# A change to a kernel

A Trainium2 kernel in Tile for eight cores. Each change is traced through the code before it is run; then its result is given, and at the end why.

## The inputs

From the reference program:

~~~python
D_MODEL = 1024
BATCH = 1
SEQ = 2048
DEPTH = 1
MIX_WIDTH = D_MODEL
ATTN_HEAD_DIM = 64
ATTN_WIDTH = MIX_WIDTH // 2
ATTN_HEADS = ATTN_WIDTH // ATTN_HEAD_DIM
ATTN_KV_HEADS = ATTN_HEADS // 4
ATTN_KV_WIDTH = ATTN_KV_HEADS * ATTN_HEAD_DIM
WINDOW = 128
ATTN_BLOCK = 128
HGRN_KEY_DIM = 128
HGRN_WIDTH = MIX_WIDTH - ATTN_WIDTH
HGRN_HEADS = HGRN_WIDTH // HGRN_KEY_DIM
HGRN_VAL_DIM = HGRN_WIDTH // HGRN_HEADS
HGRN_KEY_WIDTH = HGRN_HEADS * HGRN_KEY_DIM
CHUNK = 64
IN_SPLITS = (ATTN_WIDTH, ATTN_KV_WIDTH, ATTN_KV_WIDTH, HGRN_KEY_WIDTH, HGRN_KEY_WIDTH, HGRN_WIDTH, HGRN_WIDTH)
IN_COLS = sum(IN_SPLITS)
IN_OFFSETS = tuple(int(s) for s in np.cumsum(IN_SPLITS)[:-1])
D_FF = ((8 * D_MODEL) // 3 + 255) // 256 * 256
CONV_WIDTH = 3
N_MOD = 6
EPS = 1e-6
kernel_name = "hymba_style_swa_sink_hgrn2_convffn_adaln"
_drawn_inputs = setup_float32
def setup_float32(seed: int = 0) -> dict:
    key = jax.random.key(0)
    ks = jax.random.split(key, 18)
    f32 = jnp.float32
    def normal(k, shape, scale):
        return jax.random.normal(k, shape, f32) * scale
    def gain(k, shape):
        return 1.0 + 0.05 * jax.random.normal(k, shape, f32)
    return {
        "x": normal(ks[0], (BATCH, SEQ, D_MODEL), 1.0),
        "c": normal(ks[1], (BATCH, D_MODEL), 1.0),
        "ada_w": normal(ks[2], (DEPTH, D_MODEL, N_MOD * D_MODEL), 0.5 * D_MODEL ** -0.5),
        "ada_b": normal(ks[3], (DEPTH, N_MOD * D_MODEL), 0.02),
        "mix_norm_g": gain(ks[4], (DEPTH, D_MODEL)),
        "w_in": normal(ks[5], (DEPTH, D_MODEL, IN_COLS), D_MODEL ** -0.5),
        "b_in": normal(ks[6], (DEPTH, IN_COLS), 0.02),
        "attn_sinks": normal(ks[7], (DEPTH, ATTN_HEADS), 0.5),
        "attn_out_g": gain(ks[8], (DEPTH, ATTN_WIDTH)),
        "hgrn_lb_logits": normal(ks[9], (DEPTH + 1, HGRN_KEY_WIDTH), 0.5),
        "hgrn_out_g": gain(ks[10], (DEPTH, HGRN_WIDTH)),
        "w_out": normal(ks[11], (DEPTH, MIX_WIDTH, D_MODEL), MIX_WIDTH ** -0.5),
        "ffn_norm_g": gain(ks[12], (DEPTH, D_MODEL)),
        "w_up": normal(ks[13], (DEPTH, D_MODEL, 2 * D_FF), D_MODEL ** -0.5),
        "conv_w": normal(ks[14], (DEPTH, CONV_WIDTH, D_FF), CONV_WIDTH ** -0.5),
        "conv_b": normal(ks[15], (DEPTH, D_FF), 0.02),
        "w_down": normal(ks[16], (DEPTH, D_FF, D_MODEL), D_FF ** -0.5),
        "final_norm_g": gain(ks[17], (D_MODEL,)),
    }
def setup_float32(seed=0):
    import zlib
    import numpy as np
    out = dict(_drawn_inputs(seed))
    spreads = {}
    factors = {'mix_norm_g': 4.266,
     'b_in': 4.078,
     'attn_sinks': 200.0,
     'attn_out_g': 25.741,
     'hgrn_lb_logits': 8.0,
     'hgrn_out_g': 7.74,
     'ffn_norm_g': 4.108,
     'conv_b': 26.143}
    for name, (base, spread) in spreads.items():
        noise = np.random.default_rng([zlib.crc32(name.encode()), seed]).standard_normal(out[name].shape)
        drawn = base * np.exp(spread * noise) if base else spread * noise
        out[name] = __import__('jax').numpy.asarray(drawn.astype(out[name].dtype))
    for name, factor in factors.items():
        out[name] = (out[name] * factor).astype(out[name].dtype)
    return out
def setup_inputs():
    return {k: jnp.asarray(v).astype(jnp.bfloat16) for k, v in setup_float32(0).items()}
~~~

## The kernel

This version passes the check below. Parts that the changes do not touch are left out, as marked.

~~~python
import numpy as np
import concourse.bass as bass
import concourse.tile as tile
from concourse import mybir
from concourse.libnrt import PhysicalAddress, get_dma_mask_from_physical, logical_to_physical_core_id
A = mybir.AluOpType
AF = mybir.ActivationFunctionType
AX = mybir.AxisListType
BF = mybir.dt.bfloat16
F32 = mybir.dt.float32
U8 = mybir.dt.uint8
EPS = 1e-6
ALL = [list(range(8))]
CORES = ("core_a", "core_b", "hbm")
def input_shard_spec():
    return {"c": (None, CORES), "ada_w": (None, CORES, None)}
def _tables():
    import ml_dtypes
    bf = ml_dtypes.bfloat16
    s = np.arange(128)[:, None]
    t = np.arange(128)[None, :]
    masks = np.zeros((128, 576), np.uint8)
# ... lines 23 to 48 left out
def kernel(tc, ins, outs):
# ... lines 50 to 56 left out
    V, S, P, T, Q = nc.vector, nc.scalar, nc.gpsimd, nc.tensor, nc.sync
    def mm(o, l, r, st, sp, **k):
        return T.matmul(o, lhsT=l, rhs=r, start=st, stop=sp, **k)
    def dep(inst, on, sync=True):
        tc.add_manual_dep(inst.ins, on.ins.name, mybir.DependencyInfo(
            mybir.DependencyClass.Sync if sync else mybir.DependencyClass.NoSync, mybir.DependencyReason.DATA))
    with tc.sbuf_pool(name="main", bufs=1) as mp, tc.sbuf_pool(name="wts", bufs=9) as wp, \
            tc.psum_pool(name="ps", bufs=2) as pp:
        def mt(shape, dt, name):
            return mp.tile(shape, dt, name=name)
        def wtile(name):
            return wp.tile([128, 8, 512], BF, name=name, tag="w")
        def ps(tag, shape, dt=F32):
            return pp.tile(shape, dt, name="ps_" + tag, tag=tag)
# ... lines 71 to 76 left out
        stB = mt([128, 128], BF, "stB")
        vA = mt([128, 102], F32, "vA")
        vB = mt([128, 88], F32, "vB")
        Gf = mt([128, 8], F32, "Gf")
        modT = mt([128, 48], F32, "modT")
        xs = mt([128, 3, 1024], BF, "xs")
        x1 = mt([128, 2, 1024], BF, "x1")
# ... lines 84 to 98 left out
        def rstd(o, ss, n):
            V.tensor_scalar(out=o, in0=ss, scalar1=1.0 / n, scalar2=EPS, op0=A.mult, op1=A.add)
            P.tensor_tensor(out=o, in0=o, in1=nhalf[:, 0:o.shape[1]], op=A.pow)
        epsT = mt([128, 1], F32, "epsT")
        V.memset(epsT[:], EPS)
        def rstd_s(o, ss, n, bias=None):
            S.activation(o, ss, AF.Sqrt, scale=1.0 / n, bias=(epsT if bias is None else bias)[:])
            V.reciprocal(o, o)
        loads = []
        def load(o, i):
            d = Q.dma_start(out=o, in_=i)
            if len(loads) >= 3:
                dep(d, loads[-3])
            loads.append(d)
            return d
        def load_w(wt, src):
            load(wt[:, 0:4, 0:src.shape[2]], src[:, 0:4, :])
            load(wt[:, 4:8, 0:src.shape[2]], src[:, 4:8, :])
        ada = ins["ada_w"][0]
        with tc.sbuf_pool(name="p1", bufs=1) as p1:
            def t1(shape, dt, name, **k):
                return p1.tile(shape, dt, name=name, **k)
# ... lines 121 to 142 left out
            for j in range(3):
                V.memset(d1[:, 257 * j:257 * j + 1], 1.0)
            zw = t1([128, 512], BF, "zw")
            V.memset(zw[:], 0.0)
            def warm(n):
                for _ in range(n):
                    pw = ps("att", [128, 512])
                    mm(pw[:], zw[:, 0:128], zw[:], True, True)
            warm(8)
            S.activation(scol[:], ccol[:], AF.Silu)
            pm = ps("mm", [128, 48])
            for j in range(16):
                mm(pm[:, j:j + 1], w_ada1[:, j * 128:(j + 1) * 128], scol[:], True, True)
            gate0 = V.tensor_copy(mym[:], pm[:, 0:16])
            with tc.collective(replica_groups=ALL, shared_outs=[ev1[:]], sems=1) as cc:
# ... lines 158 to 195 left out
            def load_up(base, nm):
                l = []
                for gi in range(6):
                    wt = wtile("w_%s%d" % (nm, gi))
                    n = 512 if gi < 5 else 256
                    load_w(wt, wup[:, :, base + gi * 512:base + gi * 512 + n])
                    l.append(wt)
                return l
# ... lines 204 to 213 left out
            def junkt():
                return t1([128, 1024], BF, "junk", bufs=1)
# ... lines 216 to 232 left out
            T.transpose(pst[:, 0:102], stA[0:102, :], ident[0:102, 0:102])
            va_cp = S.copy(vA[:], pst[:, 0:102])
            dep(va_cp, sq1, False)
            b_in = lambda ch: vA[:, 64 + ch:65 + ch]
            V.tensor_reduce(modT[:, 0:16], ev1[:].rearrange("p r c -> p c r"), AX.X, A.add)
            V.tensor_tensor(out=modT[:, 0:16], in0=modT[:, 0:16], in1=vA[:, 0:16], op=A.add)
            Gm = t1([128, 8], F32, "Gm")
            V.scalar_tensor_tensor(out=Gm[:], in0=modT[:, 8:16], scalar=1.0, in1=vA[:, 48:56], op0=A.add, op1=A.mult)
            hT = t1([128, 8, 384], BF, "hT")
            for kk in range(8):
                tp = ps(("tp", "lev", "att", "mm")[kk % 4], [128, 384])
                for i in (1, 2, 0):
                    mm(tp[:, i * 128:(i + 1) * 128], xs[:, i, kk * 128:(kk + 1) * 128], dgh[i][:], True, False)
                    mm(tp[:, i * 128:(i + 1) * 128], xs[:, i, kk * 128:(kk + 1) * 128], dgl[i][:], False, True)
                if kk % 2:
                    S.activation(hT[:, kk, :], tp[:], AF.Identity, bias=modT[:, kk:kk + 1], scale=Gm[:, kk:kk + 1])
                else:
                    V.tensor_scalar(out=hT[:, kk, :], in0=tp[:], scalar1=Gm[:, kk:kk + 1], scalar2=modT[:, kk:kk + 1], op0=A.mult, op1=A.add)
            lbt = t1([128, 4], F32, "lbt")
            c01 = t1([128, 12], F32, "c01")
            P.tensor_tensor(out=lbt[:], in0=vA[:, 94:98], in1=vA[:, 98:102], op=A.subtract)
            S.activation(lbt[:], lbt[:], AF.Tanh, scale=0.5)
            P.tensor_scalar(out=vA[:, 90:94], in0=vA[:, 90:94], scalar1=0.5, scalar2=None, op0=A.mult)
            P.tensor_scalar(out=c01[:, 0:4], in0=lbt[:], scalar1=0.25, scalar2=0.75, op0=A.mult, op1=A.add)
            P.tensor_scalar(out=c01[:, 4:8], in0=lbt[:], scalar1=-0.25, scalar2=0.25, op0=A.mult, op1=A.add)
            P.tensor_scalar(out=c01[:, 8:12], in0=vA[:, 74:78], scalar1=0.5, scalar2=None, op0=A.mult)
            own = slice(128, 384)
            def projT(wt, c0, src, o):
                for kk in range(8):
                    m = mm(o, wt[:, kk, c0:c0 + 128], hT[:, kk, src], kk == 0, kk == 7)
                return m
            with tc.manual_schedule(engines={mybir.EngineType.PE}):
                for g in range(2):
                    pf = ps("mm", [128, 2, 256])
# ... lines 267 to 280 left out
                mineS = t1([128, 584], BF, "mineS")
                evS = t1([128, 8, 584], BF, "evS")
                KST = t1([128, 2, 4, 128], BF, "KST")
                Dm = mym2[:, 32:36]
                KE = []
# ... lines 286 to 293 left out
                for b in range(2):
                    pi = ps("mm", [128, 512])
                    for kk in range(8):
                        mm(pi[:], hT[:, kk, 128 + b * 128:256 + b * 128], w["i"][:, kk, :], kk == 0, False)
                    mm(pi[:], ones[0:1, :], brow[:, 0:512], False, True)
                    S.copy(vi[:, b, :], pi[:])
                def qproj(g):
                    pq = ps("mm", [128, 2, 256])
# ... lines 302 to 318 left out
                pm2 = ps("mm", [128, 32])
                for j in range(32):
                    m2 = mm(pm2[:, j:j + 1], w_ada2[:, j * 128:(j + 1) * 128], scol[:], True, True)
                S.copy(mym2[:, 0:32], pm2[:])
                V.tensor_copy(mineS[:, 512:548], mym2[:])
# ... lines 324 to 329 left out
                S.copy(mineS[:, 0:512], pS[:].rearrange("p h v -> p (h v)"))
                with tc.collective(replica_groups=ALL, shared_outs=[evS[:]], sems=1) as cc:
                    inc = cc.remote_dma_broadcast_einops(evS[:], mineS[:], remote_sem=cc.sems[0], repeat="R p f -> S p R f")
                    cc.wait_inc(cc.sems[0], inc, acquire=[evS[:]])
                qproj(1)
                for g in range(2):
# ... lines 336 to 347 left out
                vd = t1([128, 2, 128], BF, "vd")
                sg = t1([128, 2, 512], BF, "sg")
                qaT = t1([128, 4, 256], BF, "qaT")
                bq = t1([128, 4], F32, "bq")
                P.tensor_scalar(out=bq[:], in0=vA[:, 64:68], scalar1=0.125, scalar2=None, op0=A.mult)
                pgs = []
                def fill():
                    pka = ps("mm", [128, 384])
# ... lines 356 to 361 left out
                    pva = ps("mm", [128, 3, 128])
                    for i in range(3):
                        for kk in range(8):
                            mm(pva[:, i, :], hT[:, kk, i * 128:(i + 1) * 128], w["kv"][:, kk, 128:256], kk == 0, False)
                        mm(pva[:, i, :], ones[0:1, :], brow[:, 1024:1152], False, True)
                        if i == 1:
                            yield
                    S.copy(va[:], pva[:])
                    P.tensor_tensor(out=vd[:], in0=va[:, 1:3, :], in1=va[:, 0:2, :], op=A.subtract)
                    pk2 = ps("mm", [128, 384])
                    mm(pk2[:], perm, kT[:], True, True)
                    S.copy(kT2[:], pk2[:])
                    yield
                    for g in range(2):
                        pq = ps("mm", [128, 2, 256])
# ... lines 377 to 385 left out
                    for b in range(2):
                        pg = ps("mm", [128, 512])
                        for kk in range(8):
                            mm(pg[:], hT[:, kk, 128 + b * 128:256 + b * 128], w["g"][:, kk, :], kk == 0, False)
                            if kk == 3:
                                yield
                        mm(pg[:], ones[0:1, :], brow[:, 512:1024], False, True)
                        tg = t1([128, 512], BF, "tg1", bufs=2)
                        S.activation(tg[:], pg[:], AF.Tanh, scale=0.5)
                        pgs.append((b, tg, pg))
                        yield
                filler = fill()
                def fl(n=1):
                    for _ in range(n):
                        next(filler, None)
                scX = t1([128, 4, 128], BF, "scX")
                def lev_diag(g):
                    pl = ps("lev", [128, 4, 128])
                    for h2 in range(2):
                        for b in range(2):
                            mm(pl[:, h2 * 2 + b, :], kraw[g][:, h2, b * 128:(b + 1) * 128], qraw[g][:, h2, b * 128:(b + 1) * 128], True, True)
                    V.copy_predicated(score[g][:], masks[:, 0:128].unsqueeze(1).to_broadcast([128, 4, 128]), pl[:])
                anchors = []
                def lev_step(l, g):
                    B = 1 << l
                    nb = 256 // (2 * B)
                    qv = Qs[g][:].rearrange("p h (n two b) -> p h n two b", two=2, b=B)
                    kv = Ks[g][:].rearrange("p h (n two b) -> p h n two b", two=2, b=B)
                    if l < 7:
                        hn = 64 // B
                        pl = ps("lev", [128, 4, 64])
                        for h2 in range(2):
                            for b in range(2):
                                mm(pl[:, h2 * 2 + b, :].rearrange("p (n b) -> p n b", b=B), Ks[g][:, h2, b * 128:(b + 1) * 128], qv[:, h2, b * hn:(b + 1) * hn, 1, :], True, True)
                        if l <= 4:
                            sv = score[g][:].rearrange("p q (n two b) -> p q n two b", two=2, b=B)[:, :, :, 1, :]
                            mk = masks[:, 256 + 64 * l:320 + 64 * l].rearrange("p (n b) -> p n b", b=B).unsqueeze(1).to_broadcast([128, 4, hn, B])
                            V.copy_predicated(sv, mk, pl[:].rearrange("p q (n b) -> p q n b", b=B))
                        elif l == 5:
                            S.copy(score[g][0:32, :, 32:64], pl[0:32, :, 0:32])
                            S.copy(score[g][64:96, :, 96:128], pl[64:96, :, 32:64])
                        else:
                            S.copy(score[g][0:64, :, 64:128], pl[0:64, :, :])
                    else:
                        pl = ps("lev", [128, 2, 128])
                        for h2 in range(2):
                            mm(pl[:, h2, :], Ks[g][:, h2, 0:128], Qs[g][:, h2, 128:256], True, True)
                        S.copy(scX[:, g * 2:g * 2 + 2, :], pl[:])
                    tv = tots[g][l].rearrange("p h (n two) -> p h n two", two=2)
                    if l < 7:
                        anchors.append(V.tensor_tensor(out=qv[:, :, :, 1, :], in0=qv[:, :, :, 1, :], in1=tv[:, :, :, 0].unsqueeze(3).to_broadcast([128, 2, nb, B]), op=A.mult))
                        (V if l < 2 else P).tensor_tensor(out=kv[:, :, :, 0, :], in0=kv[:, :, :, 0, :], in1=tv[:, :, :, 1].unsqueeze(3).to_broadcast([128, 2, nb, B]), op=A.mult)
                    else:
                        for h2 in range(2):
                            V.tensor_scalar(out=Qs[g][:, h2, 128:256], in0=Qs[g][:, h2, 128:256], scalar1=tots[g][l][:, h2, 0:1], scalar2=None, op0=A.mult)
                mixT = t1([128, 8, 256], BF, "mixT")
                sinkf = t1([128, 8], F32, "sinkf")
                nsink = t1([128, 8], F32, "nsink")
                sk = V.tensor_copy(sinkf[:], sink[:])
                V.tensor_scalar(out=nsink[:], in0=sinkf[:], scalar1=-1.0, scalar2=None, op0=A.mult)
                A_ = []
                for b in range(2):
                    A_.append(dict(pe=t1([128, 8, 128], BF, "pe", bufs=2), mx=t1([128, 8], F32, "mx", bufs=2), den=t1([128, 8], F32, "den", bufs=2),
                                   nm=t1([128, 8], F32, "nm", bufs=2), es=t1([128, 8], F32, "es", bufs=2)))
                def att_scores(b, cp):
                    d = A_[b]
                    mx, nm, pe, den = d["mx"], d["nm"], d["pe"], d["den"]
                    tg = "tp" if b else "att"
                    pa = [ps(tg, [128, 2, 256]), ps(tg, [128, 2, 256])]
                    for hf in range(2):
                        hs = slice(hf * 64, hf * 64 + 64)
                        ksrc = kT if hf == cp else kT2
                        if b == 0:
                            mm(pa[hf][:].rearrange("p a b -> p (a b)"), rb[hs, :], pat[hs, :], True, False, skip_group_check=True)
                        for u in range(2):
                            mm(pa[hf][:, u, :], qaT[hs, cp * 2 + u, b * 128:(b + 1) * 128], ksrc[hs, b * 128:b * 128 + 256], b != 0, True, skip_group_check=True)
                    for hf in range(2):
                        hh = bass.ds(cp * 4 + hf, 2, step=2)
                        V.copy_predicated(pa[hf][:, :, 0:128], masks[:, 128:256].unsqueeze(1).to_broadcast([128, 2, 128]), pa[hf][:, :, 128:256])
                        V.tensor_reduce(mx[:, hh], pa[hf][:, :, 0:128], AX.X, A.max)
                        V.scalar_tensor_tensor(out=nm[:, hh], in0=mx[:, hh], scalar=-1.0, in1=nsink[:, hh], op0=A.mult, op1=A.min)
                        for u in range(2):
                            h = cp * 4 + u * 2 + hf
                            S.activation(pe[:, h, :], pa[hf][:, u, 0:128], AF.Exp, bias=nm[:, h:h + 1], accum_out=den[:, h:h + 1])
                def att_es(b):
                    d = A_[b]
                    V.tensor_tensor(out=d["es"][:], in0=sinkf[:], in1=d["nm"][:], op=A.add)
                    S.activation(d["es"][:], d["es"][:], AF.Exp)
                def att_t(b):
                    d = A_[b]
                    pe, den, es, nm = d["pe"], d["den"], d["es"], d["nm"]
                    ptp = ps("tp" if b else "att", [128, 8, 128], BF)
                    for h in range(8):
                        T.transpose(ptp[:, h, :], pe[:, h, :], ident)
                    d["pT"] = pT = t1([128, 8, 128], BF, "pT", bufs=2)
                    d["pTc"] = pTc = t1([128, 8, 128], BF, "pTc", bufs=2)
                    S.copy(pT[:], ptp[:])
                    V.tensor_tensor(out=pTc[:], in0=pT[:], in1=triT.unsqueeze(1).to_broadcast([128, 8, 128]), op=A.mult)
                    V.tensor_tensor(out=den[:], in0=den[:], in1=es[:], op=A.add)
                    V.reciprocal(den[:], den[:])
                def att_pv(b):
                    d = A_[b]
                    pT, pTc, den = d["pT"], d["pTc"], d["den"]
                    po = ps("tp", [128, 8, 64])
                    for h in range(8):
                        kvh = h // 4
                        mm(po[:, h, :], pT[:, h, :], va[:, b, kvh * 64:kvh * 64 + 64], True, False)
                        mm(po[:, h, :], pTc[:, h, :], vd[:, b, kvh * 64:kvh * 64 + 64], False, True)
                    d["at"] = at = t1([128, 512], BF, "at", bufs=2)
                    V.tensor_tensor(out=at[:].rearrange("p (h d) -> p h d", d=64), in0=po[:], in1=den[:].unsqueeze(2).to_broadcast([128, 8, 64]), op=A.mult)
                    ssa = t1([128, 1], F32, "ssa", bufs=2)
                    S.activation(junkt()[:, 0:512], at[:], AF.Square, accum_out=ssa[:])
                    rstd_s(ssa[:], ssa[:], 512)
                    d["dga"] = dga = t1([128, 128], BF, "dga", bufs=2)
                    V.tensor_scalar(out=dga[:], in0=ident, scalar1=ssa[:], scalar2=None, op0=A.mult)
                def att_out(b):
                    d = A_[b]
                    pt = ps("tp", [128, 4, 128])
                    for ch in range(4):
                        mm(pt[:, ch, :], d["at"][:, ch * 128:(ch + 1) * 128], d["dga"][:], True, True)
                    for ch in range(4):
                        S.activation(mixT[:, ch, b * 128:(b + 1) * 128], pt[:, ch, :], AF.Copy, scale=vA[:, 86 + ch:87 + ch])
                O_ = [dict(), dict()]
                def hg_o(b):
                    po = ps("att", [128, 4, 128])
                    for h in range(4):
                        mm(po[:, h, :], score[h // 2][:, (h % 2) * 2 + b, :], vi[:, b, h * 128:(h + 1) * 128], h == 0, False, skip_group_check=True)
                        if b == 1:
                            mm(po[:, h, :], scX[:, h, :], vi[:, 0, h * 128:(h + 1) * 128], False, False, skip_group_check=True)
                    for h in range(4):
                        mm(po[:, h, :], Qs[h // 2][:, h % 2, b * 128:(b + 1) * 128], Sin[:, h, :], False, h == 3, skip_group_check=True)
                    ssr = t1([128, 4], F32, "ssr", bufs=2)
                    for h in range(4):
                        S.activation(junkt()[:, 0:128], po[:, h, :], AF.Square, accum_out=ssr[:, h:h + 1])
                    rstd_s(ssr[:], ssr[:], 128)
                    rc = t1([128, 4, 128], BF, "rc", bufs=2)
                    V.tensor_tensor(out=rc[:], in0=po[:], in1=sg[:, b, :].rearrange("p (h v) -> p h v", v=128), op=A.mult)
                    dgr = dgs[b]
                    for h in range(4):
                        V.tensor_scalar(out=dgr[:, h, :], in0=ident, scalar1=ssr[:, h:h + 1], scalar2=None, op0=A.mult)
                    O_[b]["rc"], O_[b]["dgr"] = rc, dgr
                def hg_t(b):
                    rc = O_[b]["rc"]
                    pt = ps("tp", [128, 4, 128])
                    for h in range(4):
                        mm(pt[:, h, :], rc[:, h, :], O_[b]["dgr"][:, h, :], True, True)
                    for h in range(4):
                        if h < 2:
                            S.activation(mixT[:, 4 + h, b * 128:(b + 1) * 128], pt[:, h, :], AF.Copy, scale=vA[:, 90 + h:91 + h])
                    V.tensor_tensor(out=mixT[:, 6:8, b * 128:(b + 1) * 128], in0=pt[:, 2:4, :], in1=vA[:, 92:94].unsqueeze(2).to_broadcast([128, 2, 128]), op=A.mult)
                def oprojA(b, n):
                    po = O_[b][n] = ps("lev" if b else "mm", [128, 512])
                    for kk in range(4):
                        mm(po[:], mixT[:, kk, b * 128:(b + 1) * 128], wout[n][:, kk, :], kk == 0, False)
                def oprojB(b, n):
                    if n == 0:
                        O_[b]["ss1"] = t1([128, 2], F32, "ss1", bufs=2)
                    ss1 = O_[b]["ss1"]
                    cs = slice(n * 512, n * 512 + 512)
                    po = O_[b][n]
                    for kk in range(4, 8):
                        mm(po[:], mixT[:, kk, b * 128:(b + 1) * 128], wout[n][:, kk, :], False, kk == 7)
                    mg = t1([128, 512], BF, "mg", bufs=2)
                    V.tensor_tensor(out=mg[:], in0=po[:], in1=gbm[:, cs], op=A.mult)
                    V.tensor_tensor(out=x1[:, b, cs], in0=mg[:], in1=xs[:, 1 + b, cs], op=A.add)
                    S.activation(junkt()[:, 0:512], x1[:, b, cs], AF.Square, accum_out=ss1[:, n:n + 1])
                    if n == 1:
                        rs1 = t1([128, 1], F32, "rs1", bufs=2)
                        bs1 = t1([128, 1], F32, "bs1", bufs=2)
                        V.tensor_scalar(out=bs1[:], in0=ss1[:, 0:1], scalar1=1.0 / 1024, scalar2=EPS, op0=A.mult, op1=A.add)
                        rstd_s(rs1[:], ss1[:, 1:2], 1024, bs1)
                        O_[b]["dg1"] = dg1 = t1([128, 128], BF, "dg1", bufs=2)
                        V.tensor_scalar(out=dg1[:], in0=ident, scalar1=rs1[:], scalar2=None, op0=A.mult)
                def h2_t(b):
                    dg1 = O_[b]["dg1"]
                    for hf in range(2):
                        tp = ps("tp", [128, 4, 128])
                        for u in range(4):
                            kk = hf * 4 + u
                            mm(tp[:, u, :], x1[:, b, kk * 128:(kk + 1) * 128], dg1[:], True, True)
                        for u in range(4):
                            kk = hf * 4 + u
                            dst = h2T[:, kk, 2 + b * 128:130 + b * 128]
                            if hf:
                                S.activation(dst, tp[:, u, :], AF.Identity, bias=modT[:, 24 + kk:25 + kk], scale=Gf[:, kk:kk + 1])
                            else:
                                V.tensor_scalar(out=dst, in0=tp[:, u, :], scalar1=Gf[:, kk:kk + 1], scalar2=modT[:, 24 + kk:25 + kk], op0=A.mult, op1=A.add)
                def vgrp(b, jq):
                    nj = 4 if jq < 5 else 2
                    pv = ps("mm", [128, 4, 128])
                    for u in range(nj):
                        for kk in range(8):
                            mm(pv[:, u, :], wv[jq][:, kk, u * 128:u * 128 + 128], h2T[:, kk, 2 + b * 128:130 + b * 128], kk == 0, kk == 7)
                    dst = vT[:, jq * 4:jq * 4 + nj, b * 128:(b + 1) * 128]
                    if jq % 2:
                        S.copy(dst, pv[:, 0:nj, :])
                    else:
                        V.tensor_copy(dst, pv[:, 0:nj, :])
                Z = t1([128, 33], F32, "Z")
                z1 = t1([128, 33], F32, "z1")
                P.memset(Z[:], 0.0)
                P.memset(z1[:], 0.0)
                for j in range(5):
                    P.memset(z1[:, 8 * j:8 * j + 1], 1.0)
                lev_diag(0)
                fl()
                lev_diag(1)
                fl()
                lev_step(0, 0)
                fl()
                lev_step(0, 1)
                fl()
                lev_step(1, 0)
                fl()
                lev_step(1, 1)
                fl()
                lev_step(2, 0)
                fl()
                att_scores(0, 0)
                lev_step(2, 1)
                fl()
                lev_step(3, 0)
                att_scores(1, 0)
                fl()
                lev_step(3, 1)
                fl()
                att_scores(0, 1)
                lev_step(4, 0)
                fl()
                lev_step(4, 1)
                fl()
                lev_step(5, 0)
                ez = t1([128, 8, 4], F32, "ez")
                V.tensor_tensor(out=ez[:], in0=evS[:, :, 544:548], in1=evS[:, :, 580:584], op=A.add)
                Zv = Z[:, 0:32].rearrange("p (h j) -> p h j", j=8)[:, :, 1:8]
                Zj = Zv.rearrange("p h j -> p j h")
                V.scalar_tensor_tensor(out=Zj, in0=ez[:, 1:8, :], scalar=-1.0, in1=rt[:, 1:8].unsqueeze(2).to_broadcast([128, 7, 4]), op0=A.add, op1=A.mult)
                V.tensor_scalar(out=Zv, in0=Zv, scalar1=1.0, scalar2=None, op0=A.add)
                Ws = t1([128, 32], F32, "Ws")
                V.tensor_tensor_scan(out=Ws[:, ::-1], data0=Z[:, 1:33][:, ::-1], data1=z1[:, 1:33][:, ::-1], initial=0.0, op0=A.mult, op1=A.add)
                V.tensor_tensor(out=Ws[:].rearrange("p (h j) -> p h j", j=8), in0=Ws[:].rearrange("p (h j) -> p h j", j=8), in1=rt[:, 0:8].unsqueeze(1).to_broadcast([128, 4, 8]), op=A.mult)
                att_scores(1, 1)
                fl()
                lev_step(5, 1)
                att_es(0)
                att_es(1)
                att_t(0)
                lev_step(6, 0)
                lev_step(6, 1)
                es2 = t1([128, 8, 36], F32, "es2")
                V.tensor_tensor(out=es2[:], in0=evS[:, :, 512:548], in1=evS[:, :, 548:584], op=A.add)
                V.tensor_reduce(modT[:, 16:48], es2[:, :, 0:32].rearrange("p r c -> p c r"), AX.X, A.add)
                V.tensor_tensor(out=modT[:, 16:48], in0=modT[:, 16:48], in1=vA[:, 16:48], op=A.add)
                V.scalar_tensor_tensor(out=Gf[:], in0=modT[:, 32:40], scalar=1.0, in1=vA[:, 56:64], op0=A.add, op1=A.mult)
                mtb = t1([128, 48], BF, "mtb")
                V.tensor_copy(mtb[:, 16:48], modT[:, 16:48])
                V.tensor_copy(mtb[:, 0:16], modT[:, 0:16])
                pst = ps("tp", [128, 128], BF)
                T.transpose(pst[:, 0:88], stB[0:88, :], ident[0:88, 0:88])
                S.copy(vB[:], pst[:, 0:88])
                lev_step(7, 0)
                lev_step(7, 1)
                dgs = []
                for h in range(4):
                    dg = t1([128, 7, 128], BF, "dgs%d" % h)
                    (P if h >= 2 else V).tensor_tensor(out=dg[:], in0=ident.unsqueeze(1).to_broadcast([128, 7, 128]), in1=Ws[:, h * 8:h * 8 + 7].unsqueeze(2).to_broadcast([128, 7, 128]), op=A.mult)
                    dgs.append(dg)
                sqd = t1([128, 1], F32, "sqd")
                S.activation(sqd[:], A_[1]["es"][:, 0:1], AF.Sqrt)
                att_t(1)
                att_pv(0)
                pSi = ps("lev", [128, 4, 128])
                Sin = t1([128, 4, 128], BF, "Sin")
                for h in range(4):
                    for j in range(7):
                        mm(pSi[:, h, :], dgs[h][:, j, :], evS[:, j, h * 128:(h + 1) * 128], j == 0, j == 6)
                S.copy(Sin[:, 0:2, :], pSi[:, 0:2, :])
                V.tensor_copy(Sin[:, 2:4, :], pSi[:, 2:4, :])
                for b, tg, pg in pgs:
                    V.scalar_tensor_tensor(out=sg[:, b, :], in0=tg[:], scalar=1.0, in1=pg[:], op0=A.add, op1=A.mult)
                pst = ps("tp", [128, 128], BF)
                T.transpose(pst[0:48, :], mtb[:], ident)
                modR = t1([48, 128], BF, "modR")
                S.copy(modR[:], pst[0:48, :])
                hg_o(0)
                hg_o(1)
                att_out(0)
                att_pv(1)
                for gt, c0 in ((gbm, 16),):
                    for q in range(2):
                        pgb = ps("lev", [128, 4, 128])
                        for u in range(4):
                            r = c0 + q * 4 + u
                            mm(pgb[:, u, :], ident[0:48, r:r + 1].to_broadcast([48, 128]), modR[:], True, True)
                        (V.tensor_copy if q else S.copy)(gt[:, q * 512:(q + 1) * 512], pgb[:].rearrange("p a b -> p (a b)"))
                oprojA(0, 0)
                oprojA(0, 1)
                pw = ps("lev", [128, 512])
                mm(pw[:], zw[:, 0:128], zw[:], True, True)
                hg_t(0)
                oprojB(0, 0)
                oprojB(0, 1)
                att_out(1)
                for gt, c0 in ((gbf, 40),):
                    for q in range(2):
                        pgb = ps("att", [128, 4, 128])
                        for u in range(4):
                            r = c0 + q * 4 + u
                            mm(pgb[:, u, :], ident[0:48, r:r + 1].to_broadcast([48, 128]), modR[:], True, True)
                        (V.tensor_copy if q else S.copy)(gt[:, q * 512:(q + 1) * 512], pgb[:].rearrange("p a b -> p (a b)"))
                hg_t(1)
                oprojA(1, 0)
                oprojA(1, 1)
                h2_t(0)
                oprojB(1, 0)
                oprojB(1, 1)
                for jq in range(2):
                    vgrp(0, jq)
                h2_t(1)
                V.tensor_copy(hl[:].rearrange("p (k t) -> p k t", t=2), h2T[:, :, 256:258])
                with tc.collective(replica_groups=ALL, shared_outs=[evH[:]], sems=1) as cc:
                    inc = cc.remote_dma_broadcast_einops(evH[:], hl[:], remote_sem=cc.sems[0], repeat="R p f -> S p R f")
                    cc.wait_inc(cc.sems[0], inc, acquire=[evH[:]])
                hsel = t1([128, 8, 16], F32, "hsel")
                V.tensor_tensor(out=hsel[:], in0=evH[:], in1=rt[:, 8:16].unsqueeze(2).to_broadcast([128, 8, 16]), op=A.mult)
                with nc.allow_low_precision(reason="one-hot selection"):
                    V.tensor_reduce(h2T[:, :, 0:2], hsel[:].rearrange("p r (k t) -> p k t r", t=2), AX.X, A.add)
                for jq in range(2, 6):
                    vgrp(0, jq)
                for jq in range(6):
                    vgrp(1, jq)
        with tc.sbuf_pool(name="p2", bufs=1, reuse_waits="tile") as p2:
            wu = load_up(0, "u")
            wd = []
            for gi in range(6):
                wt = wtile("w_d%d" % gi)
                n = 4 if gi < 5 else 2
                wf = wt[:].rearrange("p a b -> p (a b)").rearrange("p (a b) -> p a b", b=1024)
                for c in range(0, n, 2):
                    load(wf[:, c:c + 2, :], wdn[:, gi * 4 + c:gi * 4 + c + 2, :])
                wd.append(wf)
            aT = p2.tile([128, 22, 256], BF, name="aT")
            recv = [[p2.tile([128, 8, 256], BF, name="recv%d_%d" % (e, i)) for i in range(n)] for e, n in enumerate((4, 2, 2))]
            ob = [p2.tile([128, n], BF, name="ob%d" % e) for e, n in enumerate((1024, 512, 512))]
            for rl in recv:
                for t in rl:
                    P.memset(t[:], 0.0)
            pmF = p2.tile([128, 128], F32, name="pmF")
            P.tensor_tensor(out=pmF[:], in0=ident, in1=perm, op=A.add)
            gbS = p2.tile([128, 512], BF, name="gbS")
            fgS = p2.tile([128, 512], BF, name="fgS")
            for d_, s_ in ((gbS, gbf), (fgS, fg)):
                for hf in range(2):
                    hs = slice(hf * 64, hf * 64 + 64)
                    P.tensor_copy(d_[hs, :], s_[hs, hf * 512:hf * 512 + 512])
            x1S = [p2.tile([128, 512], BF, name="x1S%d" % e) for e in range(2)]
            for e in range(2):
                for hf in range(2):
                    S.dma_start(out=x1S[e][hf * 64:hf * 64 + 64, :], in_=x1[e * 64:e * 64 + 64, 1, hf * 512:hf * 512 + 512])
            for j in range(22):
                pu = ps("att" if j % 2 else "lev", [128, 258])
                for kk in range(8):
                    mm(pu[:], wu[j // 4][:, kk, (j % 4) * 128:(j % 4) * 128 + 128], h2T[:, kk, :], kk == 0, kk == 7)
                ta = p2.tile([128, 256], F32, name="ta", bufs=3)
                tb = p2.tile([128, 256], F32, name="tb", bufs=3)
                sl = p2.tile([128, 256], BF, name="sl", bufs=3)
                S.activation(ta[:], pu[:, 2:258], AF.Identity, bias=vB[:, 66 + j:67 + j], scale=vB[:, 44 + j:45 + j])
                V.scalar_tensor_tensor(out=tb[:], in0=pu[:, 1:257], scalar=vB[:, 22 + j:23 + j], in1=ta[:], op0=A.mult, op1=A.add)
                V.scalar_tensor_tensor(out=tb[:], in0=pu[:, 0:256], scalar=vB[:, j:j + 1], in1=tb[:], op0=A.mult, op1=A.add)
                S.activation(sl[:], tb[:], AF.Silu)
                V.tensor_tensor(out=aT[:, j, :], in0=sl[:], in1=vT[:, j, :], op=A.mult)
            outv = out[0].rearrange("(r b p) d -> b p r d", b=2, p=128)
            sq0 = p2.tile([128, 1], F32, name="sq0")
            S.activation(sq0[:], sl[:, 0:1], AF.Square)
            S.activation(sq0[:], sq0[:], AF.Sqrt, bias=epsT[:])
            def rstd_a(o, ss):
                S.activation(o, ss, AF.Sqrt, scale=1.0 / 1024, bias=epsT[:])
                V.reciprocal(o, o)
            def gather(e):
                rv = [t[:] for t in recv[e]]
                n = len(rv)
                with tc.collective(replica_groups=ALL, shared_outs=rv, sems=n, stream="gather%d" % e) as cc:
                    for arm in tc.SwitchCoreId([mybir.EngineType.Pool], n=128):
                        rk = arm.logical % 8
                        tgt = logical_to_physical_core_id(arm.logical - rk, arm.node_id_4, trn_type="TRN2")
                        tp_ = PhysicalAddress.from_phys(tgt, node_id=arm.node_id_4)
                        cc.wait_entry_barrier(synchronizes=rv)
                        if rk != 0:
                            m = get_dma_mask_from_physical(int(arm) % 128, tgt)
                            for i in range(n):
                                cc.remote_dma(recv[e][i][:, rk, :], ob[e][:, i * 256:(i + 1) * 256], remote_sem=cc.sems[i], pid=tp_.pnc, routing_id=tp_.rid, dma_engine_mask=m)
                        else:
                            tot = 0
                            for q in range(1, 8):
                                sp = logical_to_physical_core_id(arm.logical + q, arm.node_id_4, trn_type="TRN2")
                                tot += bin(get_dma_mask_from_physical(sp, tgt)).count("1")
                            for i in range(n):
                                P.tensor_copy(recv[e][i][:, 0, :], ob[e][:, i * 256:(i + 1) * 256])
                                cc.wait_inc(cc.sems[i], tot, acquire=[recv[e][i][:]])
            ss2 = p2.tile([128, 2], F32, name="ss2")
            for n in range(2):
                po = ps("tp", [128, 512])
                for j in range(22):
                    mm(po[:], aT[:, j, 0:128], wd[j // 4][:, j % 4, n * 512:(n + 1) * 512], j == 0, j == 21)
                cs = slice(n * 512, n * 512 + 512)
                tg = p2.tile([128, 512], BF, name="tg", bufs=2)
                V.tensor_tensor(out=tg[:], in0=po[:], in1=gbf[:, cs], op=A.mult)
                V.tensor_tensor(out=x1[:, 0, cs], in0=x1[:, 0, cs], in1=tg[:], op=A.add)
                jk = p2.tile([128, 512], BF, name="jk", bufs=2)
                S.activation(jk[:], x1[:, 0, cs], AF.Square, accum_out=ss2[:, n:n + 1])
            rs2 = p2.tile([128, 1], F32, name="rs2", bufs=3)
            V.tensor_tensor(out=rs2[:], in0=ss2[:, 0:1], in1=ss2[:, 1:2], op=A.add)
            rstd_a(rs2[:], rs2[:])
            V.scalar_tensor_tensor(out=ob[0][:], in0=x1[:, 0, :], scalar=rs2[:], in1=fg[:], op0=A.mult, op1=A.mult)
            gather(0)
            for i in range(4):
                Q.dma_start(out=outv[0][:, :, i * 256:(i + 1) * 256], in_=recv[0][i][:])
            for e in (1, 2):
                po = ps("tp", [128, 512])
                ts_ = slice(64 + e * 64, 128 + e * 64)
                for j in range(22):
                    for n in range(2):
                        mm(po[n * 64:n * 64 + 64, :], aT[:, j, ts_], wd[j // 4][:, j % 4, n * 512:(n + 1) * 512], j == 0, j == 21, skip_group_check=True)
                tg = p2.tile([128, 512], BF, name="tg", bufs=2)
                V.tensor_tensor(out=tg[:], in0=po[:], in1=gbS[:], op=A.mult)
                xe = x1S[e - 1]
                V.tensor_tensor(out=xe[:], in0=xe[:], in1=tg[:], op=A.add)
                jk = p2.tile([128, 512], BF, name="jk", bufs=2)
                se = p2.tile([128, 1], F32, name="se", bufs=2)
                S.activation(jk[:], xe[:], AF.Square, accum_out=se[:])
                pe_ = ps("mm", [128, 1])
                mm(pe_[:], pmF[:], se[:], True, True)
                rs2 = p2.tile([128, 1], F32, name="rs2", bufs=3)
                rstd_a(rs2[:], pe_[:])
                V.scalar_tensor_tensor(out=ob[e][:], in0=xe[:], scalar=rs2[:], in1=fgS[:], op0=A.mult, op1=A.mult)
                gather(e)
                for i in range(2):
                    for n in range(2):
                        o0 = n * 512 + i * 256
                        Q.dma_start(out=outv[1][e * 64 - 64:e * 64, :, o0:o0 + 256], in_=recv[e][i][n * 64:n * 64 + 64, :, :])
~~~

## The check

Each version is built for the chip and then run in the instruction-level simulator with its race detector on. The run must end, and the outputs must be finite and agree with the reference within bounds. A version can fail by a data race, a semaphore race, a deadlock, NaN or inf, wrong values, a read of memory that it has not written, or a refusal by the build. The simulator fills memory that was never written with NaN and refuses most reads of bytes that still belong to an earlier tile. Tile gives a tile its slot at its first write; tiles of one tag take their slots in the order in which the code first writes them, while other ready work may be reordered; a deadlock over slots is found when the kernel is built. The race detector takes semaphore waits and drains, with what follows from them, as order. Queue order serves between TensorE's matmuls and transposes, except in the row-tile case below; on another engine it does not order a compute instruction's write after an earlier compute instruction's read, whatever the distance. It also counts as data races, when nothing orders them, two engines on one PSUM bank and 32-partition quadrant, reads included; two matmuls from different row tiles of one tiling mode into one bank and quadrant; and two Pool instructions in which different Q7 cores both read or both write the same 16 partitions, the cores being counted from each operand's start partition. A wait on an engine's compute instruction covers its earlier compute instructions. Most reads of SBUF or PSUM bytes last written under another tensor's name are refused, padding included.

## Change 1, to the kernel above

~~~diff
--- before.py
+++ after.py
@@ -661,8 +661,6 @@
                         mm(pSi[:, h, :], dgs[h][:, j, :], evS[:, j, h * 128:(h + 1) * 128], j == 0, j == 6)
                 S.copy(Sin[:, 0:2, :], pSi[:, 0:2, :])
                 V.tensor_copy(Sin[:, 2:4, :], pSi[:, 2:4, :])
-                for b, tg, pg in pgs:
-                    V.scalar_tensor_tensor(out=sg[:, b, :], in0=tg[:], scalar=1.0, in1=pg[:], op0=A.add, op1=A.mult)
                 pst = ps("tp", [128, 128], BF)
                 T.transpose(pst[0:48, :], mtb[:], ident)
                 modR = t1([48, 128], BF, "modR")
@@ -670,6 +668,8 @@
                 hg_o(0)
                 hg_o(1)
                 att_out(0)
+                for b, tg, pg in pgs:
+                    V.scalar_tensor_tensor(out=sg[:, b, :], in0=tg[:], scalar=1.0, in1=pg[:], op0=A.add, op1=A.mult)
                 att_pv(1)
                 for gt, c0 in ((gbm, 16),):
                     for q in range(2):
@@ -679,10 +679,8 @@
                             mm(pgb[:, u, :], ident[0:48, r:r + 1].to_broadcast([48, 128]), modR[:], True, True)
                         (V.tensor_copy if q else S.copy)(gt[:, q * 512:(q + 1) * 512], pgb[:].rearrange("p a b -> p (a b)"))
                 oprojA(0, 0)
+                hg_t(0)
                 oprojA(0, 1)
-                pw = ps("lev", [128, 512])
-                mm(pw[:], zw[:, 0:128], zw[:], True, True)
-                hg_t(0)
                 oprojB(0, 0)
                 oprojB(0, 1)
                 att_out(1)
~~~

### Trace

1. The hunks.
 - Hunk 1 removes, from after the `Sin` copies, the loop over `pgs` that writes `sg[:, b, :]` from `tg` (SBUF) and `pg` (PSUM tag "mm").
 - Hunk 2 puts that same loop after `hg_o(0)`, `hg_o(1)` and `att_out(0)`, before `att_pv(1)`.
 - Hunk 3 drops a scratch matmul into a "lev" bank (`pw`, from `zw`) and moves `hg_t(0)` between `oprojA(0, 0)` and `oprojA(0, 1)`.

2. Accesses of `sg` in the printed code. It is made by `sg = t1([128, 2, 512], BF, "sg")`, which writes nothing. The printed writes are the two trips of `for b, tg, pg in pgs: V.scalar_tensor_tensor(out=sg[:, b, :], ...)`. The printed reads are in `hg_o`: `V.tensor_tensor(out=rc[:], in0=po[:], in1=sg[:, b, :].rearrange("p (h v) -> p h v", v=128), op=A.mult)`. The parts of `fill` left out stand between `pka` and `pva` and in the q loop; they are not visible, and each trip of the printed gate loop ends with `pgs.append((b, tg, pg))` and a `yield`, which defers the gate product to this loop.

3. Is `hg_o` only a definition, with its read recorded later? The body runs at the call. `hg_o(0)` records its `po` matmuls, the squares, `rstd_s`, then the product reading `sg[:, 0, :]`, 512 columns on 128 partitions. `hg_o(1)` does the same with `sg[:, 1, :]`. Both calls now precede the first trip of the moved loop. In the version before, both trips of the loop preceded both calls.

4. Could the dependency tracking repair the order? Tile derives read-after-write from accesses already recorded. At the product in `hg_o(0)` no write of `sg` has been recorded, so there is no producer to wait for. The later write can only be placed behind this read as write-after-read. The scheduler's freedom among ready work therefore cannot put the producer first. The tile also takes its slot at its first write, so at this read `sg` has no written bytes under its own name.

5. Do the bytes hold something legal by chance? `sg` has the default single buffer and its own name as tag, and it is not made in a loop, so no earlier `sg` tile filled the slot. The bytes are either unwritten, hence NaN, or belong to an earlier tile, whose read is refused. The value is not masked: it multiplies `po` into `rc`, `hg_t` multiplies `rc` by `dgr`, and `mixT` feeds `oprojB`. The fault is in a used path.

6. Does keeping `pg` alive longer jam the "mm" banks? The tag has two slots, held by `pg` for b=0 and b=1. Between the old place and the new one, `hg_o` takes "att" twice and `att_out(0)` takes "tp" once. The next "mm" tile is `po` in `oprojA(0, 0)`, still after the moved loop. The slots are released before that request, so the move adds no cycle here. `tg1` has `bufs=2` and exactly two tiles.

7. Are both `pgs` entries present? By hand `fl()` is called 13 times. The printed yields of `fill` are one in pva, one after pk2, and two for each b in the gate loop; the rest are partly left out. Neither the calls nor the generator changed, so the list has the same entries at both places.

8. `hg_t(0)` earlier. It needs `O_[0]["rc"]` and `["dgr"]`, both set in `hg_o(0)`, and one "tp" bank. It writes `mixT` chunks 4 to 7 of block 0. `oprojA(0, 1)` reads chunks 0 to 3, written by `att_out(0)`, so it does not need those results. `oprojB(0, 0)` reads chunks 4 to 7 and still follows `hg_t(0)`. On TensorE the matmuls start and complete in program order, and the two tags name different banks. The swap in itself is harmless.

9. The removed `pw`. Nothing reads it. Its "lev" slot goes unused, and the next "lev" tiles are those of `oprojA(1, 0)` and `oprojA(1, 1)`, each waiting for release of a `pgb` bank already copied to `gbm`. The Trainium skill's page on the tensor engine ties idle gaps to clock rate only, so this can cost time and not values.

10. Weighing. One fault stands: `hg_o(0)` reads `sg[:, 0, :]` before any printed instruction writes it, on every schedule, and `hg_o(1)` repeats it for b=1. NaN in the output would be its consequence, but the read comes first. A builder that rejects a tile read without a slot is a smaller possibility, as refusal or as a wait that never ends. The forecast is a read of unwritten memory at the `rc` product in `hg_o(0)`.

Verdict before the run: it reads memory that it has not written, or goes out of bounds (chance of passing: 3 in 100).

### Result

The version read memory that it had not written, or went out of bounds.

~~~text
concourse.bass_interp.WorkerFailure: Worker process crashed during simulation: 1 (exit code 1), 2 (exit code 1), 3 (exit code 1), 4 (exit code 1), 5 (exit code 1), 6 (exit code 1), 7 (exit code 1), 8 (exit code 1)
Worker 1 raised RuntimeError: Attempt to read data for sbuf tensor sg_620 (id: 109) accessed memory that's uninitialized
(The other workers' errors are in this exception's `raised`, and on stderr.)
~~~

## Trying a fix

Steps 3 to 5 found this fault: the message's tensor `sg_620` (id 109) is the tile `sg`, uninitialized at the `rc` product in `hg_o(0)`, and all eight workers crashed. The moved `pgs` loop must precede both `hg_o` calls; directly before them keeps it later than originally.

~~~diff
--- before.py
+++ after.py
@@ -666,9 +666,9 @@
                 modR = t1([48, 128], BF, "modR")
                 S.copy(modR[:], pst[0:48, :])
+                for b, tg, pg in pgs:
+                    V.scalar_tensor_tensor(out=sg[:, b, :], in0=tg[:], scalar=1.0, in1=pg[:], op0=A.add, op1=A.mult)
                 hg_o(0)
                 hg_o(1)
                 att_out(0)
-                for b, tg, pg in pgs:
-                    V.scalar_tensor_tensor(out=sg[:, b, :], in0=tg[:], scalar=1.0, in1=pg[:], op0=A.add, op1=A.mult)
                 att_pv(1)
                 for gt, c0 in ((gbm, 16),):
~~~

Both halves of `sg` are now written before either `hg_o` reads them, so the products get producers to wait for. The two `mm` banks are released before `oprojA(0, 0)` asks for one, and no tile is added. The first fault hid the earlier `hg_t(0)` and the missing `pw`; `hg_t(0)` still follows its inputs and precedes `oprojB(0, 0)`, and `pw` had no reader. A hidden slot or bank fault is the small remaining risk. Chance of passing: 94 in 100.

The patched version passed the check.

The run confirms that writing `sg` before the calls is enough, and that the earlier `hg_t(0)` and the dropped `pw` pass together; neither was run alone, nor was the patched version run on a chip. The patch cures the fault but gives up placing the product after `att_out(0)`. "must precede both `hg_o` calls" is too strict: each half could be written inside `hg_o`, before the `rc` product. That the read was in `hg_o(0)` is inferred.

## Why change 1 failed

The deciding rule is that a read depends only on writes traced before it, whatever the scheduler later does with ready work. It follows from the code's order together with the check's rule on unwritten memory. Before the change, both trips of the loop were traced ahead of `hg_o(0)`, and that made them producers of the products that read `sg`.

A chip would be harmed (not run). The Trainium skill's PSUM page gives VectorE a strict FIFO queue, so the product would be computed from leftover SBUF bytes, and `rc` would carry them through `mixT` into the output.

The trace in hindsight. The forecast was right. Step 3 decided it, by running the calls in trace order against the moved loop; steps 2, 4 and 5 support it. The recount of 13 `fl()` calls in step 7 holds, as does step 6's next "mm" tile in `oprojA(0, 0)`. Step 6's list of tiles in between leaves out `pst`, another "tp" tile, which does not touch the "mm" slots. Steps 2 and 7 leaned on the left-out parts of `fill`; the message shows that no unseen line initializes all that is read. It also settles step 10's doubt: the build accepted the kernel and the read was caught in simulation. Steps 8 and 9 judged the earlier `hg_t(0)` and the missing `pw` harmless; the patched version keeps both and passes.

To carry over. When a write of a tile, or a call of a Python helper that reads it, is moved, expand each helper at its call and check that the bytes it reads are written earlier in trace order, since Tile cannot wait for a write traced later.
